# One hybrid decoder layer: SSD scan, windowed attention and gated feed-forward

A Trainium2 kernel in Tile, and a series of changes to it. Each change is traced through the code, then its result is given.

The kernel runs one layer over 1024 prompt tokens and 32 sample tokens: norm, projections, a convolution with an SSD scan, windowed attention with a key cache, an output projection and a gated feed-forward block. Most large products split each fp32 operand into two `F32R` parts, `hi` and `lo`, and add three matmuls in PSUM. SBUF is a stack of pools: `cp`, `hp` and `wp` stay open throughout, while `px`, `pc`, `p3`, `pa`, `pw` and `p1` are opened and closed by phase, the last two on the right side. Intermediate results pass between phases through DRAM tiles such as `kst_d` and `mix_d`. Generators stepped by `pipelined` and `merge` interleave the phases, and the order between engines follows from tracked reads and writes of tiles.

## The inputs

The reference program's inputs, by name, type and shape:

~~~text
x_prompt: float32 [1, 1024, 1024]
x_sample: float32 [1, 32, 1024]
cache_attn_k: float32 [1, 1, 512, 8, 64]
cache_attn_v: float32 [1, 1, 512, 8, 64]
state_ssm: float32 [1, 1, 8, 64, 128]
state_conv: float32 [1, 1, 3, 1024]
norm_mix_g: float32 [1, 1024]
w_in: float32 [1, 1024, 3080]
conv_w: float32 [1, 4, 1024]
conv_b: float32 [1, 1024]
dt_bias: float32 [1, 8]
a_log: float32 [1, 8]
d_skip: float32 [1, 8]
ssd_norm_g: float32 [1, 512]
q_norm_g: float32 [1, 64]
k_norm_g: float32 [1, 64]
rel_bias: float32 [1, 8, 257]
w_out: float32 [1, 1024, 1024]
norm_ffn_g: float32 [1, 1024]
w_gate: float32 [1, 1024, 2816]
w_up: float32 [1, 1024, 2816]
w_down: float32 [1, 2816, 1024]
~~~

## The kernel

This version passes the check below.

~~~python
from contextlib import ExitStack
import concourse.bass as bass
import concourse.tile as tile
from concourse import mybir
from concourse.masks import make_identity
F32 = mybir.dt.float32
F32R = mybir.dt.float32r
I32 = mybir.dt.int32
AF = mybir.ActivationFunctionType
ALU = mybir.AluOpType
AX = mybir.AxisListType
P = 128
NT = 1056
NK = NT + 512
NTILE = 8
SB = 1024
NS = 32
G3 = 352
NEG = -1e30
EPS = 1e-6
KB = 8
NF = 22
FC = 2
ZW = 264
def build(tc, a):
    nc = tc.nc
    PSUM = bass.MemoryType.PSUM
    DRAM = bass.MemoryType.DRAM
    top = ExitStack()
    def pool(name, bufs=1, space=None, stack=top, side=None):
        kw = dict(name=name, bufs=bufs)
        if space is not DRAM:
            kw["reuse_waits"] = "tile"
        if space is not None:
            kw["space"] = space
        if side is not None:
            kw["side"] = side
        return stack.enter_context(tc.tile_pool(**kw))
    cp = pool("cp")
    hp = pool("hp")
    wp = pool("wp")
    dr = pool("dr", space=DRAM)
    ps = pool("ps", space=PSUM)
    cnt = [0]
    def nm(s):
        cnt[0] += 1
        return f"{s}_{cnt[0]}"
    BUFS = {"mm": 2, "s": 2, "t": 2}
    def bank(tag, dt=F32):
        return ps.tile([P, 1024 if tag == "s" else 512], dt, tag=tag, bufs=BUFS[tag], name=nm("ps_" + tag))
    def pipelined(gens):
        gens = list(gens)
        live = []
        steps = []
        def step(g):
            if g is not None:
                live.insert(0, g)
            for x in list(live):
                try:
                    next(x)
                except StopIteration:
                    live.remove(x)
        for g in gens:
            steps.append(lambda g=g: step(g))
        return steps, lambda: [step(None) for _ in range(8) if live]
    def merge(*tracks):
        order = sorted(((k + 0.5) / len(tr), n, k) for n, tr in enumerate(tracks) for k in range(len(tr)))
        for _, n, k in order:
            tracks[n][k]()
    kst_d = dr.tile([8, P, NK], F32, name="kst_d")
    qst_d = dr.tile([P, 8, 2, NT], F32, name="qst_d")
    v_d = dr.tile([NT, 512], F32, name="v_d")
    bx_d = dr.tile([8, P, 384], F32, name="bx_d")
    tok_d = dr.tile([NT, 768], F32, name="tok_d")
    bc_d = dr.tile([P, 4, NT], F32, name="bc_d")
    z_d = dr.tile([NT, 512], F32, name="z_d")
    mix_d = dr.tile([2, 8, P, 4, 2, P], F32, name="mix_d")
    xa_d = dr.tile([SB, 1024], F32, name="xa_d")
    xb_d = dr.tile([SB, 1024], F32, name="xb_d")
    ident = cp.tile([P, P], F32, name="ident")
    make_identity(nc, ident)
    idr = cp.tile([P, P], F32R, name="idr")
    nc.vector.tensor_copy(idr, ident)
    xsT = cp.tile([P, KB, NS], F32, name="xsT")
    mixS = cp.tile([P, KB, NS], F32, name="mixS")
    x2s = cp.tile([P, 256], F32, name="x2s")
    def split_unit(src, eng=None, pl=wp, bufs=(3, 5, 5)):
        raw, hi, lo = (pl.tile([P, src.shape[-1]], dt, tag=tag, bufs=b, name=nm(tag))
                       for tag, dt, b in zip(("raw", "whi", "wlo"), (F32, F32R, F32R), bufs))
        nc.sync.dma_start(raw, src)
        nc.scalar.copy(out=hi, in_=raw)
        (eng or nc.gpsimd).tensor_tensor(lo, raw, hi, op=ALU.subtract)
        return raw, hi, lo
    def rsqrt(pl, ss, n, rows, cols):
        m = pl.tile([P, cols], F32, tag=f"rs_m{cols}", bufs=2, name=nm("rs_m"))
        r = pl.tile([P, cols], F32, tag=f"rs_r{cols}", bufs=2, name=nm("rs_r"))
        t = pl.tile([P, cols], F32, tag=f"rs_t{cols}", bufs=2, name=nm("rs_t"))
        m, r, t = m[:rows], r[:rows], t[:rows]
        nc.vector.tensor_scalar(m, ss, 1.0 / n, EPS, op0=ALU.mult, op1=ALU.add)
        ri = r.bitcast(I32)
        nc.vector.tensor_scalar(ri, m.bitcast(I32), 1, -1, op0=ALU.logical_shift_right, op1=ALU.bitwise_xor)
        nc.vector.tensor_scalar(ri, ri, 0x5F3759E0, None, op0=ALU.add)
        for _ in range(3):
            nc.vector.tensor_tensor(t, r, r, op=ALU.mult)
            nc.vector.scalar_tensor_tensor(t, t, -0.5, m, op0=ALU.mult, op1=ALU.mult)
            nc.vector.scalar_tensor_tensor(r, t, 1.5, r, op0=ALU.add, op1=ALU.mult)
        return r
    def bc3(v, n):
        return v.unsqueeze(2).broadcast_to([v.shape[0], v.shape[1], n])
    def mm3(ps_, lh, ll, rh, rl, start, stop):
        nc.tensor.matmul(ps_, lhsT=lh, rhs=rh, start=start, stop=False)
        nc.tensor.matmul(ps_, lhsT=lh, rhs=rl, start=False, stop=False)
        nc.tensor.matmul(ps_, lhsT=ll, rhs=rh, start=False, stop=stop)
    def feat_gemm(pb, wh, wl, rh, rl, j):
        c = slice(j * G3, (j + 1) * G3)
        for kb in range(KB):
            nc.tensor.matmul(pb[:, 0:G3], lhsT=wh[:, kb, :], rhs=rh[:, kb, c], start=(kb == 0), stop=False)
            nc.tensor.matmul(pb[:, 0:G3], lhsT=wh[:, kb, :], rhs=rl[:, kb, c], start=False, stop=False)
            nc.tensor.matmul(pb[:, 0:G3], lhsT=wl[:, kb, :], rhs=rh[:, kb, c], start=False, stop=(kb == KB - 1))
    def tok_gemm(units, pb, t, c0, n=256):
        c = slice(t * P, (t + 1) * P)
        for kb in range(KB):
            _, wh, wl = units[kb // 4]
            w = slice((kb % 4) * n, (kb % 4) * n + n)
            mm3(pb[:, c0:c0 + n], hT[:, kb, c], hL[:, kb, c], wh[:, w], wl[:, w], kb == 0, kb == KB - 1)
    def sample_rows(units, dst, n=256):
        pb = bank("t")
        for u, (raw, _, _) in enumerate(units):
            for g in range(4):
                nc.tensor.matmul(pb[32 * g:32 * g + 32, 0:n], lhsT=xsT[:, 4 * u + g, :],
                                 rhs=raw[:, g * n:(g + 1) * n], start=(u == 0), stop=(u == 1),
                                 tile_position=(0, 32 * g))
        nc.scalar.copy(out=dst, in_=pb[0:32, 0:n])
        for g in range(1, 4):
            nc.vector.tensor_tensor(dst, pb[32 * g:32 * g + 32, 0:n], dst, op=ALU.add)
    def norm_transpose(pl, x, rows, g, dhi, dlo, c0, raw=None, bufs=2):
        xn = pl.tile([P, 1024], F32, tag="xn", bufs=bufs, name=nm("xn"))
        ss = pl.tile([P, 1], F32, tag="ss1", bufs=2, name=nm("ss"))
        nc.scalar.activation(xn[:rows], x[:rows], AF.Square, accum_out=ss[:rows])
        r = rsqrt(pl, ss[:rows], 1024, rows, 1)
        nc.vector.scalar_tensor_tensor(xn[:rows], x[:rows], r, g[:rows], op0=ALU.mult, op1=ALU.mult)
        yield
        t = bank("s")
        for j in range(KB):
            c = 512 * (j // 4) + (j % 4) * rows
            nc.tensor.transpose(t[:, c:c + rows], xn[:rows, j * P:(j + 1) * P], ident[:rows, :rows])
        for q in range(2):
            tv = t[:, 512 * q:512 * q + 4 * rows].rearrange("p (j c) -> p j c", j=4)
            h = dhi[:, 4 * q:4 * q + 4, c0:c0 + rows]
            nc.scalar.copy(out=h, in_=tv)
            nc.vector.tensor_tensor(dlo[:, 4 * q:4 * q + 4, c0:c0 + rows], tv, h, op=ALU.subtract)
            if raw is not None:
                nc.vector.tensor_copy(raw[:, 4 * q:4 * q + 4, :], tv)
    hT = hp.tile([P, KB, NT], F32R, tag="hi", name="hT_hi")
    hL = hp.tile([P, KB, NT], F32R, tag="lo", name="hT_lo")
    stP = ExitStack()
    px = pool("px", bufs=2, stack=stP)
    gmix = px.tile([P, 1024], F32, name="gmix", bufs=1)
    TILES = (0, 8, 1, 2, 3, 4, 5, 6, 7)
    zu, zt_ = [None, None], [None, None]
    zs = [px.tile([NS, ZW], F32, tag="zs", bufs=2, name=nm("zs")) for _ in range(2)]
    def norm_tile(t):
        rows = P if t < 8 else NS
        x = px.tile([P, 1024], F32, tag="x", bufs=6, name=nm("x"))
        nc.sync.dma_start(x[:rows], a["xp"][t * P:(t + 1) * P] if t < 8 else a["xs"])
        if t == 0:
            nc.sync.dma_start(gmix, a["gmix"].partition_broadcast(P))
        yield
        yield from norm_transpose(px, x, rows, gmix, hT, hL, t * P, raw=xsT if t == 8 else None)
    def z_load(hs):
        zu[hs] = [split_unit(a["wq"][0, u]) if hs else split_unit(a["wz"][u], pl=px, bufs=(2, 2, 2)) for u in range(2)]
    def z_sample(hs):
        z = zs[hs][:, 0:256]
        sample_rows(zu[hs], zs[hs] if hs == 0 else z, ZW if hs == 0 else 256)
        if hs == 0:
            nc.vector.tensor_tensor(dtu[:NS, 8, :], zs[hs][:, 256:ZW], dtb[:NS], op=ALU.add)
        nc.scalar.activation(z, z, AF.Silu)
        nc.sync.dma_start(z_d[SB:NT, hs * 256:hs * 256 + 256], z)
    def z_tile(hs, t):
        pb = bank("mm")
        tok_gemm(zu[hs], pb, t, 0, ZW if hs == 0 else 256)
        if hs == 0:
            nc.vector.tensor_tensor(dtu[:, t, :], pb[:, 256:ZW], dtb, op=ALU.add)
        if t % 2 == 0:
            zt_[hs] = px.tile([P, 2, 256], F32, tag="zt", bufs=3, name=nm("zt"))
        nc.scalar.activation(zt_[hs][:, t % 2, :], pb[:, 0:256], AF.Silu)
        if t % 2:
            nc.sync.dma_start(
                z_d[(t - 1) * P:(t + 1) * P, hs * 256:hs * 256 + 256].rearrange("(t p) c -> p t c", p=P), zt_[hs])
    norms, norms_end = pipelined(norm_tile(t) for t in TILES)
    norms[0]()
    z_load(0)
    crow = cp.tile([P, 152], F32, name="crow")
    nc.sync.dma_start(crow, a["crow"].partition_broadcast(P))
    dtb, alog, dsk = crow[:, 0:8], crow[:, 8:16], crow[:, 16:24]
    gk = crow[:, 88:152]
    dtu = cp.tile([P, 9, 8], F32, name="dtu")
    nc.gpsimd.memset(dtu, 0.0)
    for st in norms[1:4]:
        st()
    z_sample(0)
    z_tile(0, 0)
    norms[4]()
    z_tile(0, 1)
    z_load(1)
    norms[5]()
    z_tile(0, 2)
    z_sample(1)
    z_tile(1, 0)
    z_tile(1, 1)
    norms[6]()
    z_tile(0, 3)
    z_tile(1, 2)
    norms[7]()
    z_tile(0, 4)
    z_tile(1, 3)
    norms[8]()
    z_tile(0, 5)
    z_tile(1, 4)
    norms_end()
    z_tile(0, 6)
    z_tile(1, 5)
    z_tile(0, 7)
    gq8 = cp.tile([P, 64], F32, name="gq8")
    nc.vector.tensor_scalar_mul(gq8, crow[:, 24:88], 0.125)
    cpk = cp.tile([P, 8, 8], F32, name="cpk")
    nc.sync.dma_start(cpk, a["cpk"])
    upper = cp.tile([P, P], F32, name="upper")
    nc.gpsimd.memset(upper, 1.0)
    nc.gpsimd.affine_select(out=upper, in_=upper, pattern=[[1, P]], compare_op=ALU.is_ge, fill=0.0, base=0,
                            channel_multiplier=-1)
    lowf = cp.tile([P, P], F32, name="lowf")
    nc.gpsimd.memset(lowf, 1.0)
    nc.gpsimd.affine_select(out=lowf, in_=lowf, pattern=[[-1, P]], compare_op=ALU.is_gt, fill=0.0, base=0,
                            channel_multiplier=1)
    lowr = cp.tile([P, P], F32R, name="lowr")
    nc.vector.tensor_copy(lowr, lowf)
    dt_all = cp.tile([P, 9, 8], F32, name="dt_all")
    dA = cp.tile([P, 9, 8], F32, name="dA")
    dAh = cp.tile([P, 9, 8], F32R, name="dAh")
    dAl = cp.tile([P, 9, 8], F32R, name="dAl")
    eq = cp.tile([P, 9, 8], F32, name="eq")
    de = cp.tile([P, 9, 8], F32, name="de")
    cd = cp.tile([P, 9, 8], F32, name="cd")
    rr = px.tile([8, 257], F32, name="rr", bufs=1)
    nc.sync.dma_start(rr, a["relr"])
    xe = px.tile([8, 384], F32, name="xe", bufs=1)
    nc.vector.memset(xe, 0.0)
    nc.vector.tensor_scalar(xe[:, 127:383], rr[:, 0:256], rr[:, 0:1], None, op0=ALU.subtract)
    def xbc_unit(cb):
        return split_unit(a["wx"][cb])
    xunits = [xbc_unit(0)]
    z_tile(1, 6)
    z_tile(1, 7)
    nc.sync.dma_start(bx_d, xe.unsqueeze(1).broadcast_to([8, P, 384]))
    stP.close()
    stX = ExitStack()
    pc = pool("pc", bufs=2, stack=stX)
    stR = ExitStack()
    p1 = pool("p1", bufs=2, stack=stR, side="right")
    def xbc_block(cb):
        _, wh, wl = xunits.pop(0)
        if cb < 7:
            xunits.append(xbc_unit(cb + 1))
        wh = wh.rearrange("p (k c) -> p k c", k=KB)
        wl = wl.rearrange("p (k c) -> p k c", k=KB)
        xr = pc.tile([P, NT + 6], F32, tag="xr", bufs=2, name=nm("xr"))
        nc.gpsimd.memset(xr[:, 0:3], 0.0)
        nc.gpsimd.tensor_copy(xr[:, 3 + SB:6 + SB], cpk[:, cb, 5:8])
        for j in range(3):
            pb = bank("mm")
            feat_gemm(pb, wh, wl, hT, hL, j)
            e = min((j + 1) * G3, SB)
            nc.scalar.copy(out=xr[:, 3 + j * G3:3 + e], in_=pb[:, 0:e - j * G3])
            if e < (j + 1) * G3:
                nc.scalar.copy(out=xr[:, 6 + SB:6 + NT], in_=pb[:, e - j * G3:G3])
        nc.sync.dma_start(a["o_cp"][:, cb, :], xr[:, SB:SB + 3])
        nc.sync.dma_start(a["o_cs"][:, cb, :], xr[:, NT + 3:NT + 6])
        xc = pc.tile([P, NT + 3], F32, tag="xc", bufs=2, name=nm("xc"))
        nc.vector.tensor_scalar(xc, xr[:, 0:NT + 3], cpk[:, cb, 0:1], cpk[:, cb, 4:5], op0=ALU.mult, op1=ALU.add)
        for tap in range(1, 4):
            nc.vector.scalar_tensor_tensor(xc, xr[:, tap:tap + NT + 3], cpk[:, cb, tap:tap + 1], xc, op0=ALU.mult,
                                           op1=ALU.add)
        nc.scalar.activation(xc, xc, AF.Silu)
        if cb >= 4:
            nc.sync.dma_start(bc_d[:, cb - 4, 0:SB], xc[:, 0:SB])
            nc.sync.dma_start(bc_d[:, cb - 4, SB:NT], xc[:, SB + 3:NT + 3])
        yield
        if cb < 6:
            for q in range(3):
                n = 4 if q < 2 else 1
                rows = P if q < 2 else NS
                tb = bank("t")
                for j in range(n):
                    c0 = (4 * q + j) * P if q < 2 else SB + 3
                    nc.tensor.transpose(tb[:rows, j * P:(j + 1) * P], xc[:, c0:c0 + rows], ident)
                tt = pc.tile([P, 4, P], F32, tag="tk", bufs=2, name=nm("tk"))
                nc.scalar.copy(out=tt[:rows, 0:n, :], in_=tb[:rows, 0:n * P].rearrange("p (j c) -> p j c", j=n))
                r0 = 512 * q
                nc.sync.dma_start(
                    tok_d[r0:r0 + n * rows, cb * P:(cb + 1) * P].rearrange("(j p) c -> p j c", p=rows),
                    tt[:rows, 0:n, :])
    def dt_block():
        yield
        ones = pc.tile([P, P], F32, name="ones", bufs=1)
        nc.vector.memset(ones, 1.0)
        u = dtu
        na = pc.tile([P, 9, 8], F32, tag="dtn", bufs=1, name="dtn")
        nc.vector.scalar_tensor_tensor(na, u, -1.0, u, op0=ALU.mult, op1=ALU.min)
        e = pc.tile([P, 9, 8], F32, tag="dte", bufs=1, name="dte")
        nc.scalar.activation(e, na, AF.Exp)
        w1 = pc.tile([P, 9, 8], F32, tag="dtw", bufs=1, name="dtw")
        nc.vector.tensor_scalar(w1, e, 1.0, None, op0=ALU.add)
        ln = pc.tile([P, 9, 8], F32, tag="dtl", bufs=1, name="dtl")
        nc.scalar.activation(ln, w1, AF.Ln)
        nc.vector.tensor_scalar(na, w1, -1.0, None, op0=ALU.add)
        nc.vector.tensor_tensor(e, e, na, op=ALU.subtract)
        nc.vector.reciprocal(w1, w1)
        nc.vector.tensor_tensor(e, e, w1, op=ALU.mult)
        nc.vector.tensor_tensor(ln, ln, e, op=ALU.add)
        nc.vector.memset(dt_all, 0.0)
        for sl in ((slice(0, P), slice(0, 8)), (slice(0, NS), slice(8, 9))):
            nc.vector.scalar_tensor_tensor(dt_all[sl], u[sl], 0.0, ln[sl], op0=ALU.max, op1=ALU.add)
        ea = pc.tile([P, 8], F32, tag="ea", bufs=1, name="ea")
        nc.scalar.activation(ea, alog, AF.Exp)
        nc.vector.scalar_tensor_tensor(dA, dt_all, -1.0, ea.unsqueeze(1).broadcast_to([P, 9, 8]), op0=ALU.mult,
                                       op1=ALU.mult)
        nc.vector.tensor_copy(dAh, dA)
        nc.vector.tensor_tensor(dAl, dA, dAh, op=ALU.subtract)
        tb = bank("t")
        dAf = dA.rearrange("p t h -> p (t h)")
        for j, m in enumerate((upper, lowf, ones)):
            nc.tensor.matmul(tb[:, j * 72:(j + 1) * 72], lhsT=m, rhs=dAf, start=True, stop=True)
        for j, o in enumerate((eq, de, cd)):
            nc.scalar.activation(o.rearrange("p t h -> p (t h)"), tb[:, j * 72:(j + 1) * 72], AF.Exp)
    def cache_keys(hd):
        raw = pc.tile([P, 512], F32, tag="ck", bufs=2, name=nm("ck"))
        nc.sync.dma_start(raw[0:64], a["ckT"][hd])
        nc.sync.dma_start(raw[64:128], a["ckT"][hd])
        yield
        k = pc.tile([P, 512], F32R, tag="ckr", bufs=2, name=nm("ckr"))
        nc.scalar.copy(out=k, in_=raw)
        nc.vector.tensor_tensor(k[64:128], raw[64:128], k[64:128], op=ALU.subtract)
        nc.sync.dma_start(kst_d[hd, :, NT:NK], k.bitcast(F32))
    def xbc_step(cb):
        ck = cache_keys(cb)
        next(ck)
        yield from xbc_block(cb)
        yield from ck
    blocks, blocks_end = pipelined([xbc_step(0), dt_block()] + [xbc_step(cb) for cb in range(1, 8)])
    for st in blocks:
        st()
    def qk_pair(raw, tp, rows, g, hs, is_k):
        nt = raw.shape[1]
        r3 = raw.rearrange("p t h d -> p (t h) d")
        sq = p1.tile([P, 512], F32, tag="sq", bufs=1, name=nm("sq"))
        s3 = sq[:rows, 0:nt * 256].rearrange("p (h d) -> p h d", d=64)
        nc.scalar.activation(s3, r3, AF.Square)
        ss = p1.tile([P, 8], F32, tag="ss8", name=nm("ss8"))
        nc.vector.tensor_reduce(ss[:rows, 0:4 * nt], s3, axis=AX.X, op=ALU.add)
        r = rsqrt(p1, ss[:rows, 0:4 * nt], 64, rows, 4 * nt)
        nc.vector.tensor_tensor(r3, r3, bc3(r, 64), op=ALU.mult)
        nc.vector.tensor_tensor(r3, r3, g[:rows].unsqueeze(1).broadcast_to([rows, 4 * nt, 64]), op=ALU.mult)
        hc = slice(hs * 256, hs * 256 + 256)
        if is_k:
            if nt == 1:
                nc.sync.dma_start(a["o_ks"][:, hc], raw.rearrange("p t h d -> p (t h d)"))
            elif tp >= 2:
                nc.sync.dma_start(a["o_kp"][(tp - 2) * 256:(tp - 1) * 256, hc].rearrange("(t p) c -> p t c", p=P),
                                  raw.rearrange("p t h d -> p t (h d)"))
        il = p1.tile([P, 8, 2, 64], F32R, tag="il", name=nm("il"))
        nc.scalar.copy(out=il[:rows, 0:4 * nt, 0, :], in_=r3)
        nc.vector.tensor_tensor(il[:rows, 0:4 * nt, 1, :], r3, il[:rows, 0:4 * nt, 0, :], op=ALU.subtract)
        yield
        st = p1.tile([P, 4, 2 * P], F32R, tag="st", name=nm("st"))
        sf = st.bitcast(F32)
        hd = slice(4 * hs, 4 * hs + 4)
        for k in range(nt):
            tb = bank("t", F32R)
            for j in range(4):
                nc.tensor.transpose(tb[:, j * rows:(j + 1) * rows],
                                    il[:rows, 4 * k + j, :, :].rearrange("p a d -> p (a d)"), idr[:rows, :rows])
            tv = tb[:, 0:4 * rows].rearrange("p (j c) -> p j c", j=4)
            nc.scalar.copy(out=st[:, :, k * rows:(k + 1) * rows], in_=tv)
        c0, n = (2 * tp * P, 2 * P) if nt == 2 else (SB, NS)
        if is_k:
            nc.sync.dma_start(kst_d[hd, :, c0:c0 + n].rearrange("h p c -> p h c"), sf[:, :, 0:n])
        else:
            nc.sync.dma_start(qst_d[:, hd, 0, c0:c0 + n], sf[:, :, 0:n])
            nc.sync.dma_start(qst_d[0:64, hd, 1, c0:c0 + n], sf[64:128, :, 0:n])
            nc.sync.dma_start(qst_d[64:128, hd, 1, c0:c0 + n], sf[0:64, :, 0:n])
    class Slot:
        def __init__(self, hs, kind):
            self.hs, self.kind = hs, kind
        def load(self):
            self.rs = p1.tile([NS, 1, 4, 64], F32, tag="smp", bufs=2, name=nm("smp"))
            self.units = [split_unit(a["wq"][1 + 3 * self.hs + self.kind, u]) for u in range(2)]
            sample_rows(self.units, self.rs.rearrange("p t h d -> p (t h d)"))
        def piece(self, tp):
            hs, kind = self.hs, self.kind
            hc = slice(hs * 256, hs * 256 + 256)
            if tp == 4:
                rw, rows = self.rs, NS
            else:
                pb = bank("mm")
                for k in range(2):
                    tok_gemm(self.units, pb, 2 * tp + k, 256 * k)
                rw, rows = p1.tile([P, 2, 4, 64], F32, tag="raw", name=nm("rw")), P
                nc.scalar.copy(out=rw.rearrange("p t h d -> p (t h d)"), in_=pb)
            if tp == 2 and self.next:
                self.next.load()
            if kind:
                yield from qk_pair(rw, tp, rows, gk if kind == 1 else gq8, hs, kind == 1)
                return
            rf = rw.rearrange("p t h d -> p t (h d)")
            if tp == 4:
                nc.sync.dma_start(v_d[SB:NT, hc], rf[:, 0, :])
                nc.sync.dma_start(a["o_vs"][:, hc], rf[:, 0, :])
            else:
                pt_ = "(t p) c -> p t c"
                nc.sync.dma_start(v_d[tp * 256:(tp + 1) * 256, hc].rearrange(pt_, p=P), rf)
                if tp >= 2:
                    nc.sync.dma_start(a["o_vp"][(tp - 2) * 256:(tp - 1) * 256, hc].rearrange(pt_, p=P), rf)
    slots = [Slot(hs, kind) for hs in range(2) for kind in range(3)]
    for n, sl in enumerate(slots):
        sl.next = slots[n + 1] if n < 5 else None
    slots[0].load()
    pieces, pieces_end = pipelined(sl.piece(tp) for sl in slots for tp in (4, 0, 1, 2, 3))
    pieces[0]()
    blocks_end()
    stX.close()
    stS = ExitStack()
    p3 = pool("p3", bufs=2, stack=stS)
    gssd = p3.tile([P, 512], F32, name="gssd", bufs=1)
    nc.sync.dma_start(gssd, a["gssd"].partition_broadcast(P))
    def v3(x_):
        return x_.rearrange("p (h d) -> p h d", h=8)
    def ssd_chunk(c):
        rows = P if c < 8 else NS
        xb = p3.tile([P, 768], F32, tag="xb", name=nm("xb"))
        bc = p3.tile([P, 4, P], F32, tag="bc", name=nm("bc"))
        zz = p3.tile([P, 512], F32, tag="zz", name=nm("zz"))
        if c == 8:
            nc.gpsimd.memset(xb, 0.0)
            nc.gpsimd.memset(bc, 0.0)
            nc.gpsimd.memset(zz, 0.0)
        nc.sync.dma_start(xb[:rows], tok_d[c * P:c * P + rows])
        nc.sync.dma_start(bc[:, :, 0:rows], bc_d[:, :, c * P:c * P + rows])
        nc.sync.dma_start(zz[:rows], z_d[c * P:c * P + rows])
        xs = xb[:, 0:512]
        dms = []
        for d in (dAh, dAl):
            for g in range(2):
                dm = p3.tile([P, 4, P], F32R, tag="dm", bufs=4, name=nm("dm"))
                nc.gpsimd.tensor_tensor(dm, upper.unsqueeze(1).broadcast_to([P, 4, P]),
                                        bc3(d[:, c, 4 * g:4 * g + 4], P), op=ALU.mult)
                dms.append(dm)
        yield
        sg = bank("s")
        for w in range(2):
            for g in range(2):
                nc.tensor.matmul(sg[:, g * 512:(g + 1) * 512], lhsT=lowr,
                                 rhs=dms[2 * w + g].rearrange("p h q -> p (h q)"), start=(w == 0), stop=(w == 1))
        e = p3.tile([P, 8, P], F32, tag="e", name=nm("e"))
        nc.scalar.activation(e.rearrange("p h q -> p (h q)"), sg, AF.Exp)
        gb = bank("t")
        for g in range(2):
            nc.tensor.matmul(gb[:, g * P:(g + 1) * P], lhsT=bc[:, g, :], rhs=bc[:, 2 + g, :], start=True, stop=True)
        gm = p3.tile([P, 2, P], F32, tag="gm", bufs=1, name=nm("gm"))
        nc.vector.tensor_tensor(gm, gb[:, 0:256].rearrange("p (g q) -> p g q", g=2),
                                upper.unsqueeze(1).broadcast_to([P, 2, P]), op=ALU.mult)
        for g in range(2):
            eg = e[:, 4 * g:4 * g + 4, :]
            (nc.vector if g else nc.gpsimd).tensor_tensor(eg, eg, gm[:, g, :].unsqueeze(1).broadcast_to([P, 4, P]), op=ALU.mult)
        xdt = p3.tile([P, 512], F32, tag="xdt", name=nm("xdt"))
        nc.vector.tensor_tensor(v3(xdt), v3(xs), bc3(dt_all[:, c, :], 64), op=ALU.mult)
        xde = p3.tile([P, 512], F32, tag="xde", bufs=1, name=nm("xde"))
        nc.gpsimd.tensor_tensor(v3(xde), v3(xdt), bc3(de[:, c, :], 64), op=ALU.mult)
        xd = p3.tile([P, 512], F32, tag="xd", name=nm("xd"))
        nc.gpsimd.tensor_tensor(v3(xd), v3(xs), bc3(dsk, 64), op=ALU.mult)
        yield
        if c == 8:
            st_in = p3.tile([P, 512], F32, tag="h", name=nm("h"))
            nc.sync.dma_start(st_in, a["h0T"])
        else:
            st_in = states[c - 1]
        sb = bank("s")
        for g in range(2):
            nc.tensor.matmul(sb[:, g * 256:(g + 1) * 256], lhsT=xb[:, 512 + g * P:512 + (g + 1) * P],
                             rhs=xde[:, g * 256:(g + 1) * 256], start=True, stop=True)
        y = p3.tile([P, 512], F32, tag="y", name=nm("y"))
        st_out = p3.tile([P, 512], F32, tag="h", name=nm("h"))
        states[c] = st_out
        if st_in is None:
            nc.vector.tensor_copy(st_out, sb[:, 0:512])
        else:
            for g in range(2):
                nc.tensor.matmul(sb[:, 512 + g * 256:512 + (g + 1) * 256], lhsT=bc[:, 2 + g, :],
                                 rhs=st_in[:, g * 256:(g + 1) * 256], start=True, stop=True)
            nc.vector.tensor_tensor(v3(st_out), v3(st_in), bc3(cd[:, c, :], 64), op=ALU.mult)
            nc.vector.tensor_tensor(st_out, sb[:, 0:512], st_out, op=ALU.add)
            nc.vector.tensor_tensor(v3(y), v3(sb[:, 512:1024]), bc3(eq[:, c, :], 64), op=ALU.mult)
            nc.vector.tensor_tensor(xd, y, xd, op=ALU.add)
        if c >= 7:
            nc.sync.dma_start(a["o_sp" if c == 7 else "o_ss"], st_out)
        yield
        yb = bank("t")
        for h in range(8):
            nc.tensor.matmul(yb[:, h * 64:(h + 1) * 64], lhsT=e[:, h, :], rhs=xdt[:, h * 64:(h + 1) * 64],
                             start=True, stop=True)
        nc.vector.tensor_tensor(y, yb, xd, op=ALU.add)
        nc.vector.tensor_tensor(y, y, zz, op=ALU.mult)
        ss = p3.tile([P, 1], F32, tag="ssy", name=nm("ssy"))
        nc.scalar.activation(xd, y, AF.Square, accum_out=ss)
        r = rsqrt(p3, ss, 512, P, 1)
        nc.vector.scalar_tensor_tensor(y, y, r, gssd, op0=ALU.mult, op1=ALU.mult)
        yield
        tb = bank("t")
        for j in range(4):
            nc.tensor.transpose(tb[:, j * rows:(j + 1) * rows], y[:rows, j * P:(j + 1) * P], ident[:rows, :rows])
        tv = tb[:, 0:4 * rows].rearrange("p (j c) -> p j c", j=4)
        if c == 8:
            nc.vector.tensor_copy(mixS[:, 0:4, :], tv)
        else:
            yt = p3.tile([P, 4, 2, P], F32R, tag="yt", bufs=1, name=nm("yt"))
            nc.scalar.copy(out=yt[:, :, 0, :], in_=tv)
            nc.vector.tensor_tensor(yt[:, :, 1, :], tv, yt[:, :, 0, :], op=ALU.subtract)
            nc.sync.dma_start(mix_d[0, c], yt.bitcast(F32))
    states = {-1: None}
    chunks, chunks_end = pipelined(ssd_chunk(c) for c in range(9))
    merge(pieces[1:20], chunks + [lambda: None])
    chunks_end()
    stS.close()
    stA = ExitStack()
    pa = pool("pa", bufs=2, stack=stA)
    def load_pair(pair):
        ks, kc, bias = [], [], []
        vcol = slice(pair * P, (pair + 1) * P)
        for h in range(2):
            hd = 2 * pair + h
            k = pa.tile([P, NT], F32R, tag="k", bufs=3, name=nm("k"))
            nc.sync.dma_start(k.bitcast(F32), kst_d[hd, :, 0:NT])
            b = pa.tile([P, 256], F32, tag="bias", bufs=3, name=nm("bias"))
            nc.sync.dma_start(b, bass.AP(bx_d.tensor, bx_d.offset + hd * P * 384 + 127, [[383, P], [1, 256]]))
            nc.gpsimd.memset(b[0:64, 192:256], NEG)
            ks.append(k)
            bias.append(b)
        v = pa.tile([P, 8, P], F32, tag="v", bufs=2, name=nm("v"))
        nc.sync.dma_start(v, v_d[0:SB, vcol].rearrange("(t p) c -> p t c", p=P))
        return ks, v, bias
    def load_cache(pair):
        kc = []
        vcol = slice(pair * P, (pair + 1) * P)
        for h in range(2):
            k = pa.tile([P, 512], F32R, tag="kc", bufs=2, name=nm("kc"))
            nc.sync.dma_start(k.bitcast(F32), kst_d[2 * pair + h, :, NT:NK])
            kc.append(k)
        vc = pa.tile([P, 4, P], F32, tag="vc", bufs=1, name=nm("vc"))
        nc.sync.dma_start(vc, a["cv"][:, vcol].rearrange("(t p) c -> p t c", p=P))
        vn = pa.tile([NS, P], F32, tag="vn", bufs=1, name=nm("vn"))
        nc.sync.dma_start(vn, v_d[SB:NT, vcol])
        return kc, vc, vn
    def attn_unit(i, pair, pd):
        ks, v, bias = pd
        nq = P if i < 8 else NS
        lo = max(0, i - 4) if i < 8 else 0
        nb = i + 1 - lo if i < 8 else 5
        nkeys = [P] * nb
        if i == 8:
            nkeys[4] = NS
            kc, vc, vn = cache[pair]
            vs = [vc[:, j, :] for j in range(4)] + [vn]
            nears = [[(kc[h][:, 384:512], 0), (ks[h][:, SB:NT], P)] for h in range(2)]
            fars = [kc[h][:, 0:384] for h in range(2)]
        else:
            vs = [v[:, lo + j, :] for j in range(nb)]
        off = [sum(nkeys[:j]) for j in range(nb + 1)]
        ntot = off[nb]
        nnear = min(2, nb)
        nf = off[nb - nnear]
        nn = ntot - nf
        bcol = P if nb == 1 else 0
        if i < 8:
            b0 = lo * P
            nears = [[(ks[h][:, b0 + nf:b0 + ntot], 0)] for h in range(2)]
            fars = [ks[h][:, b0:b0 + nf] for h in range(2)]
        qt = pa.tile([P, 2, 2, P], F32R, tag="q", bufs=2, name=nm("q"))
        nc.sync.dma_start(qt.bitcast(F32)[:, :, :, 0:nq], qst_d[:, 2 * pair:2 * pair + 2, :, i * P:i * P + nq])
        prs, pts = [], []
        for h in range(2):
            sp = bank("s")
            c0 = 512 - nf
            if nf:
                for w in range(2):
                    nc.tensor.matmul(sp[:nq, c0:512], lhsT=qt[:, h, w, 0:nq], rhs=fars[h], start=(w == 0),
                                     stop=(w == 1))
            for kk, o in nears[h]:
                for w in range(2):
                    nc.tensor.matmul(sp[:nq, 512 + o:512 + o + kk.shape[1]], lhsT=qt[:, h, w, 0:nq], rhs=kk,
                                     start=(w == 0), stop=(w == 1))
            pr = pa.tile([P, 640], F32, tag="pr", bufs=4, name=nm("pr"))
            st_ = pa.tile([P, 8], F32, tag="st8", bufs=4, name=nm("st8"))
            if 4 <= i < 8:
                nc.vector.memset(sp[64:128, c0:c0 + 64], NEG)
            near = sp[:nq, 512:512 + nn]
            m0 = NEG
            if nf:
                m0 = st_[:nq, 3:4]
                nc.vector.tensor_reduce(m0, sp[:nq, c0:512], axis=AX.X, op=ALU.max)
            nc.vector.tensor_tensor_reduce(out=near, in0=near, in1=bias[h][:nq, bcol:bcol + nn], scale=1.0, scalar=m0,
                                           op0=ALU.add, op1=ALU.max, accum_out=st_[:nq, 4:5])
            nc.vector.tensor_scalar(st_[:nq, 0:1], st_[:nq, 4:5], -1.0, None, op0=ALU.mult)
            nc.scalar.activation(pr[:nq, 0:ntot], sp[:nq, c0:512 + nn], AF.Exp, bias=st_[:nq, 0:1],
                                 accum_out=st_[:nq, 1:2])
            nc.vector.reciprocal(st_[:nq, 2:3], st_[:nq, 1:2])
            nc.vector.tensor_scalar(pr[:nq, 0:ntot], pr[:nq, 0:ntot], st_[:nq, 2:3], None, op0=ALU.mult)
            prs.append(pr)
        yield
        n4 = min(nb, 4)
        for h in range(2):
            tb = bank("t")
            for j in range(n4):
                nc.tensor.transpose(tb[:nkeys[j], j * nq:(j + 1) * nq], prs[h][:nq, off[j]:off[j + 1]],
                                    ident[:nq, :nq])
            pt = pa.tile([P, 512], F32, tag="pt", bufs=4, name=nm("pt"))
            nc.scalar.copy(out=pt[:, 0:n4 * nq], in_=tb[:, 0:n4 * nq])
            pts.append(pt)
        if nb > 4:
            last = bank("t")
            for h in range(2):
                nc.tensor.transpose(last[:nkeys[4], h * nq:(h + 1) * nq], prs[h][:nq, off[4]:off[5]], ident[:nq, :nq])
        if nb > 4:
            pl_ = pa.tile([P, 256], F32, tag="ptl", bufs=2, name=nm("ptl"))
            nc.vector.tensor_copy(pl_[:nkeys[4], 0:2 * nq], last[:nkeys[4], 0:2 * nq])
        yield
        ob = bank("t")
        for j in range(nb):
            for h in range(2):
                rhs = pts[h][:nkeys[j], j * nq:(j + 1) * nq] if j < 4 else pl_[:nkeys[j], h * nq:(h + 1) * nq]
                nc.tensor.matmul(ob[64 * h:64 * h + 64, 0:nq], lhsT=vs[j][:nkeys[j], 64 * h:64 * h + 64], rhs=rhs,
                                 start=(j == 0), stop=(j == nb - 1), tile_position=(0, 64 * h))
        if i == 8:
            nc.vector.tensor_copy(mixS[:, 4 + pair, :], ob[:, 0:nq])
        else:
            ot = pa.tile([P, 2, P], F32R, tag="ot", bufs=2, name=nm("ot"))
            nc.scalar.copy(out=ot[:, 0, :], in_=ob[:, 0:P])
            nc.vector.tensor_tensor(ot[:, 1, :], ob[:, 0:P], ot[:, 0, :], op=ALU.subtract)
            nc.sync.dma_start(mix_d[1, i, :, pair], ot.bitcast(F32))
    wunits = [[], []]
    wsum = [None, None]
    def wout_unit(half, j):
        if j == 0:
            wsum[half] = bank("t")
        pb = wsum[half]
        wunits[half].append(split_unit(a["wo"][4 * half + j]))
        raw = wunits[half][j][0]
        for g in range(4):
            nc.tensor.matmul(pb[32 * g:32 * g + 32, 0:256], lhsT=mixS[:, 4 * half + j, :],
                             rhs=raw[:, g * 256:(g + 1) * 256], start=(j == 0), stop=(j == 3),
                             tile_position=(0, 32 * g))
        if j == 3:
            nc.vector.tensor_tensor(x2s, pb[:, 0:256], x2s, op=ALU.add)
    def wout_tile(half, t):
        units = wunits[half]
        m = pw.tile([P, 4, 2, P], F32R, tag="mx", bufs=2, name=nm("mx"))
        nc.sync.dma_start(m.bitcast(F32), mix_d[half, t])
        rows = slice(t * P, (t + 1) * P)
        x = pw.tile([P, 1024], F32, tag="x2", bufs=2, name=nm("x2"))
        nc.sync.dma_start(x, (xa_d if half else a["xp"])[rows])
        pbs = [bank("mm") for _ in range(2)]
        order = [(n, j) for n in range(2) for j in range(4)]
        if t in (0, 7):
            order = [(n, j) for j in range(4) for n in range(2)]
        for n, j in order:
            _, wh, wl = units[j]
            w = slice(n * 512, n * 512 + 512)
            mm3(pbs[n], m[:, j, 0, :], m[:, j, 1, :], wh[:, w], wl[:, w], j == 0, j == 3)
        for n in range(2):
            w = slice(n * 512, n * 512 + 512)
            nc.vector.tensor_tensor(x[:, w], pbs[n], x[:, w], op=ALU.add)
        nc.sync.dma_start((xb_d if half else xa_d)[rows], x)
        return x
    ORDER = (0, 1, 2, 3, 8, 4, 5, 6, 7)
    data, cache = {}, {}
    def unit(i, pair):
        if i == 0 and pair == 0:
            data[0] = load_pair(0)
        if i == 1:
            cache[pair] = load_cache(pair)
        if i == 6 and pair < 3:
            data[pair + 1] = load_pair(pair + 1)
        yield from attn_unit(i, pair, data[pair])
    units, units_end = pipelined(unit(i, pair) for pair in range(4) for i in ORDER)
    merge(pieces[20:] + [pieces_end], units[:12])
    stR.close()
    stW = ExitStack()
    pw = pool("pw", bufs=2, stack=stW, side="right")
    nc.sync.dma_start(x2s, a["xs4"])
    gffn = pw.tile([P, 1024], F32, name="gffn", bufs=1)
    nc.sync.dma_start(gffn, a["gffn"].partition_broadcast(P))
    fT = hp.tile([P, KB, NT], F32R, tag="hi", name="fT_hi")
    fL = hp.tile([P, KB, NT], F32R, tag="lo", name="fT_lo")
    def sample_norm():
        tmp = pw.tile([P, 1024], F32, tag="x2", bufs=2, name="x2S")
        g4, xn = tmp[:, 0:256], tmp[:, 256:512]
        sel = tmp[:, 512:640].rearrange("p (g q) -> p g q", g=4)
        for g in range(4):
            nc.sync.dma_start(g4[32 * g:32 * g + 32], a["gffn"][:, g * 256:(g + 1) * 256].partition_broadcast(NS))
        s32 = pw.tile([P, 32], F32, name="s32", bufs=1)
        nc.vector.tensor_tensor(s32, ident[:, 0:32], ident[:, 32:64], op=ALU.add)
        nc.vector.tensor_tensor(s32, s32, ident[:, 64:96], op=ALU.add)
        nc.vector.tensor_tensor(s32, s32, ident[:, 96:128], op=ALU.add)
        nc.vector.tensor_copy(sel, s32.unsqueeze(1).broadcast_to([P, 4, 32]))
        ssS = pw.tile([P, 1], F32, name="ssS", bufs=1)
        nc.scalar.activation(xn, x2s, AF.Square, accum_out=ssS)
        tb = bank("t")
        nc.tensor.matmul(tb[:, 0:1], lhsT=sel.rearrange("p g q -> p (g q)"), rhs=ssS, start=True, stop=True)
        rS = rsqrt(pw, tb[:, 0:1], 1024, P, 1)
        nc.vector.scalar_tensor_tensor(xn, x2s, rS, g4, op0=ALU.mult, op1=ALU.mult)
        tb = bank("t")
        for b in range(2):
            nc.tensor.transpose(tb[:, b * P:(b + 1) * P], xn[:, b * P:(b + 1) * P], ident)
        for b in range(2):
            tv = tb[:, b * P:(b + 1) * P].rearrange("p (g q) -> p g q", g=4)
            h = fT[:, b::2, SB:NT]
            nc.scalar.copy(out=h, in_=tv)
            nc.vector.tensor_tensor(fL[:, b::2, SB:NT], tv, h, op=ALU.subtract)
    def first_half():
        for j in range(4):
            wout_unit(0, j)
    def tail_tile(t):
        if t == 0:
            for j in range(4):
                wout_unit(1, j)
            sample_norm()
        x = wout_tile(1, t)
        yield from norm_transpose(pw, x, P, gffn, fT, fL, t * P, bufs=1)
    tails, tails_end = pipelined(tail_tile(t) for t in range(8))
    merge([first_half] + [lambda t=t: wout_tile(0, t) for t in range(8)], units[12:29])
    for n in range(7):
        units[29 + n]()
    units_end()
    for st in tails:
        st()
    tails_end()
    stA.close()
    stW.close()
    yp = pool("yp")
    p5 = pool("p5", bufs=2)
    acc_ = yp.tile([P, 8, 1024], F32, name="yacc")
    nc.sync.dma_start(acc_, xb_d.rearrange("(t p) c -> p t c", p=P))
    seq = []
    for f in range(NF):
        seq += [("g", f), ("u", f)]
        if f % FC == FC - 1:
            seq += [("d", g) for g in range(f - FC + 1, f + 1)]
    ready = {}
    def unit_of(kind, f):
        k = seq.index((kind, f))
        for nxt in seq[k:k + 3]:
            if nxt not in ready:
                src = a["wd"][nxt[1]] if nxt[0] == "d" else a["wgu"][nxt[1], "gu".index(nxt[0])]
                ready[nxt] = split_unit(src, nc.vector)
        return ready[(kind, f)]
    def gate_up(f, which, done):
        _, wh, wl = unit_of("gu"[which], f)
        wh = wh.rearrange("p (k c) -> p k c", k=KB)
        wl = wl.rearrange("p (k c) -> p k c", k=KB)
        for j in range(3):
            pb = bank("mm")
            feat_gemm(pb, wh, wl, fT, fL, j)
            done(pb[:, 0:G3], slice(j * G3, (j + 1) * G3))
    def act_block(f):
        act = p5.tile([P, NT], F32, tag="act", bufs=2, name=nm("act"))
        gate_up(f, 0, lambda pb, c: nc.scalar.activation(act[:, c], pb, AF.Silu))
        gate_up(f, 1, lambda pb, c: nc.vector.tensor_tensor(act[:, c], pb, act[:, c], op=ALU.mult))
        hi = p5.tile([P, SB], F32R, tag="ahi", bufs=4, name=nm("ahi"))
        lo = p5.tile([P, SB], F32R, tag="alo", bufs=4, name=nm("alo"))
        sm = p5.tile([P, NS], F32, tag="asm", bufs=4, name=nm("asm"))
        nc.scalar.copy(out=hi, in_=act[:, 0:SB])
        nc.vector.tensor_tensor(lo, act[:, 0:SB], hi, op=ALU.subtract)
        nc.vector.tensor_copy(sm, act[:, SB:NT])
        return hi, lo, sm
    def down(chunk, last):
        nfc = len(chunk)
        ws = [unit_of("d", f) for f, _ in chunk]
        pb = bank("t")
        for k, (f, (_, _, sm)) in enumerate(chunk):
            for g in range(4):
                nc.tensor.matmul(pb[32 * g:32 * g + 32, 0:256], lhsT=sm, rhs=ws[k][0][:, g * 256:(g + 1) * 256],
                                 start=(k == 0), stop=(k == nfc - 1), tile_position=(0, 32 * g))
        nc.vector.tensor_tensor(x2s, pb[:, 0:256], x2s, op=ALU.add)
        for t in range(8):
            c = slice(t * P, (t + 1) * P)
            pb = bank("s")
            for n in range(2):
                w = slice(n * 512, (n + 1) * 512)
                for k, (f, (hi, lo, _)) in enumerate(chunk):
                    _, wh, wl = ws[k]
                    mm3(pb[:, w], hi[:, c], lo[:, c], wh[:, w], wl[:, w], k == 0, k == nfc - 1)
            nc.vector.tensor_tensor(acc_[:, t, :], pb, acc_[:, t, :], op=ALU.add)
            if last:
                nc.sync.dma_start(a["o_yp"][c], acc_[:, t, :])
        if last:
            nc.sync.dma_start(a["o_ys"], x2s)
    chunk = []
    for f in range(NF):
        chunk.append((f, act_block(f)))
        if len(chunk) == FC or f == NF - 1:
            down(chunk, f == NF - 1)
            chunk = []
    top.close()
_OUTS = [
    ("o_yp", (1024, 1024)), ("o_ys", (128, 256)), ("o_kp", (512, 512)), ("o_vp", (512, 512)), ("o_sp", (128, 512)),
    ("o_cp", (128, 8, 3)), ("o_ks", (32, 512)), ("o_vs", (32, 512)), ("o_ss", (128, 512)), ("o_cs", (128, 8, 3)),
]
def layout_in(i):
    import numpy as np
    c = np.ascontiguousarray
    w = i["w_in"][0].reshape(8, 128, 3080)
    o = {}
    o["xp"] = i["x_prompt"][0]
    o["xs"] = i["x_sample"][0]
    o["xs4"] = i["x_sample"][0].reshape(32, 4, 256).transpose(1, 0, 2).reshape(128, 256)
    half = lambda s: w[:, :, s:s + 256].reshape(2, 4, 128, 256).transpose(0, 2, 1, 3).reshape(2, 128, 1024)
    z, v, k, q = 0, 2568, 2056, 1544
    wz = np.concatenate([w[:, :, z:z + 256], w[:, :, 1536:1544]], axis=2)
    o["wz"] = wz.reshape(2, 4, 128, ZW).transpose(0, 2, 1, 3).reshape(2, 128, 4 * ZW)
    o["wq"] = np.stack([half(z + 256)] + [half(s + 256 * h) for h in range(2) for s in (v, k, q)])
    o["wx"] = w[:, :, 512:1536].reshape(8, 128, 8, 128).transpose(2, 1, 0, 3).reshape(8, 128, 1024)
    o["wo"] = i["w_out"][0].reshape(8, 128, 1024)
    gu = np.stack([i["w_gate"][0], i["w_up"][0]])
    o["wgu"] = gu.reshape(2, 8, 128, 22, 128).transpose(3, 0, 2, 1, 4).reshape(22, 2, 128, 1024)
    o["wd"] = i["w_down"][0].reshape(22, 128, 1024)
    o["cpk"] = np.concatenate([i["conv_w"][0], i["conv_b"], i["state_conv"][0, 0]]).T.reshape(8, 128, 8).transpose(1, 0, 2)
    o["crow"] = np.concatenate([i["dt_bias"][0], i["a_log"][0], i["d_skip"][0], i["q_norm_g"][0], i["k_norm_g"][0]])[None]
    o["gssd"] = i["ssd_norm_g"]
    o["gmix"] = i["norm_mix_g"]
    o["gffn"] = i["norm_ffn_g"]
    o["relr"] = i["rel_bias"][0][:, ::-1]
    o["ckT"] = i["cache_attn_k"][0, 0].transpose(1, 2, 0)
    o["cv"] = i["cache_attn_v"][0, 0].reshape(512, 512)
    o["h0T"] = i["state_ssm"][0, 0].transpose(2, 0, 1).reshape(128, 512)
    return {k: c(v) for k, v in o.items()}
def layout_out(r):
    g = lambda k: r[k]
    ssm = lambda x: x.reshape(128, 8, 64).transpose(1, 2, 0)[None, None]
    conv = lambda x: x.transpose(2, 1, 0).reshape(1, 1, 3, 1024)
    out = (
        g("o_yp")[None],
        g("o_ys").reshape(4, 32, 256).transpose(1, 0, 2).reshape(1, 32, 1024),
        g("o_kp").reshape(1, 1, 512, 8, 64), g("o_vp").reshape(1, 1, 512, 8, 64),
        ssm(g("o_sp")), conv(g("o_cp")),
        g("o_ks").reshape(1, 1, 32, 8, 64), g("o_vs").reshape(1, 1, 32, 8, 64),
        ssm(g("o_ss")), conv(g("o_cs")),
    )
    import numpy as np
    return tuple(np.ascontiguousarray(x) for x in out)
def kernel(**inputs):
    import numpy as np
    import concourse.bacc as bacc
    from concourse.bass_utils import run_bass_kernel_spmd
    ins = layout_in({k: np.asarray(v) for k, v in inputs.items()})
    nc = bacc.Bacc("TRN2", target_bir_lowering=False, num_devices=1)
    arrays, aps = {}, {}
    for k, v in ins.items():
        arrays[f"in_{k}_dram"] = v
        aps[k] = nc.dram_tensor(f"in_{k}_dram", v.shape, mybir.dt.from_np(v.dtype), kind="ExternalInput").ap()
    for n, (k, shape) in enumerate(_OUTS):
        aps[k] = nc.dram_tensor(f"out_{n}_dram", shape, F32, kind="ExternalOutput").ap()
    with tile.TileContext(nc) as tc:
        build(tc, aps)
    r = run_bass_kernel_spmd(nc, [arrays], core_ids=[0])
    return layout_out({k: r.results[0][f"out_{n}_dram"] for n, (k, _) in enumerate(_OUTS)})
~~~

## The check

Each version is built for the chip and then run in the instruction-level simulator with its race detector on. The run must end, and the outputs must be finite and agree with the reference within bounds. A version can fail by a data race (a PSUM bank conflict among them), a semaphore race, a deadlock, NaN or inf, wrong values, a read of memory that it has not written, or a refusal by the build. The simulator fills memory that was never written with NaN and refuses most reads of bytes that still belong to an earlier tile. Tile gives a tile its slot at its first write; tiles of one tag take their slots in the order in which the code first writes them, while other ready work may be reordered; a deadlock over slots is found when the kernel is built.

## Change 1, to the kernel above

~~~diff
--- before.py
+++ after.py
@@ -168,7 +168,7 @@
         yield
         yield from norm_transpose(px, x, rows, gmix, hT, hL, t * P, raw=xsT if t == 8 else None)
     def z_load(hs):
-        zu[hs] = [split_unit(a["wq"][0, u]) if hs else split_unit(a["wz"][u], pl=px, bufs=(2, 2, 2)) for u in range(2)]
+        zu[hs] = [split_unit(a["wz"][u] if hs == 0 else a["wq"][0, u]) for u in range(2)]
     def z_sample(hs):
         z = zs[hs][:, 0:256]
         sample_rows(zu[hs], zs[hs] if hs == 0 else z, ZW if hs == 0 else 256)
~~~

The change takes the `wz` weight units of `z_load(0)` from pool `wp` with its default buffer counts, where they had two-buffer tags in `px`. Two things are to be checked: whether the `raw`, `whi` and `wlo` slots of `wp` are released in an order that lets every later `split_unit` proceed, and whether `wp`, with slots sized for 1056 columns, leaves room for every pool opened beside it.

The first five units through `wp` are `wz` 0 and 1, `wq[0]` 0 and 1, and `wx[0]`. `whi` and `wlo` have five slots, so these need no release. `raw` has three: the fourth and fifth units take slots whose last reader is `z_sample(0)`, which stands before `z_load(1)`. `wx[1]` takes the `whi` and `wlo` slots of `wz` 0, last read in `z_tile(0, 7)`, also earlier in the code. No circle arises there.

A `wz` unit has 4 × 264 = 1056 columns, 4,224 bytes, and a tag's slots take its largest tile. The 13 slots of `wp` become 54,912 bytes. With `cp` 9,056, `hp` 67,584 and `p1` 25,024, tiles padded to 32 bytes, 156,576 are taken. Of 224 KiB less 16 KiB scratch, 212,992 bytes, no more than 56,416 remain.

`p3` needs 55 KiB for its large tags and 256 bytes for its small ones, 56,576: at least 160 too many. `pa`, 57,344 bytes beside the same pools, would not fit either, but `p3` is opened first and is refused.

Verdict: the build refuses it.

Result: the version was refused by the build.

~~~text
ValueError: Not enough space for pool "p3" with 55.25 kb per partition, max_allocated=0 in MemoryType.SB. There was 54.9375 kb per partition left
  Pool allocated at kernel.py:38
  line 872, in kernel: build(tc, aps)
  line 812, in build: top.close()
~~~

## Change 2, to the kernel above

~~~diff
--- before.py
+++ after.py
@@ -141,11 +141,12 @@
         nc.vector.scalar_tensor_tensor(xn[:rows], x[:rows], r, g[:rows], op0=ALU.mult, op1=ALU.mult)
         yield
         t = bank("s")
-        for j in range(KB):
-            c = 512 * (j // 4) + (j % 4) * rows
-            nc.tensor.transpose(t[:, c:c + rows], xn[:rows, j * P:(j + 1) * P], ident[:rows, :rows])
         for q in range(2):
-            tv = t[:, 512 * q:512 * q + 4 * rows].rearrange("p (j c) -> p j c", j=4)
+            tq = t[:, 512 * q:512 * q + 4 * rows]
+            for j in range(4):
+                nc.tensor.transpose(tq[:, j * rows:(j + 1) * rows], xn[:rows, (4 * q + j) * P:(4 * q + j + 1) * P],
+                                    ident[:rows, :rows])
+            tv = tq.rearrange("p (j c) -> p j c", j=4)
             h = dhi[:, 4 * q:4 * q + 4, c0:c0 + rows]
             nc.scalar.copy(out=h, in_=tv)
             nc.vector.tensor_tensor(dlo[:, 4 * q:4 * q + 4, c0:c0 + rows], tv, h, op=ALU.subtract)
~~~

The change splits the eight transposes of `norm_transpose` into two groups of four, each followed by its own copies into `dhi`, `dlo` and `raw`. Two things are to be checked: whether the second group's writes to `t` stay in a different PSUM bank from the one the first group's copies read, and whether `tq` and the `xn` slices address the same blocks as before for 128 and 32 rows.

`t` is a `bank("s")` tile of 1024 fp32 columns, 4,096 bytes, so it spans two 2 KiB banks. Group 0 writes columns from 0 up to 4 × `rows`, 512 at the largest; group 1 starts at 512. While ScalarE and VectorE read group 0, the second group's transposes write only the second bank of `t`. The Trainium skill, page "PSUM — Partial Sum Buffer", states that accesses to different banks do not collide. Within a group, the copies read what the four transposes wrote, the subtraction reads `h`, and accesses of different engines to one bank of a tile are serialised, so tracked dependencies order all of them. Each column is written once, so nothing accumulates.

`tq` begins at 512·`q`, and its slice `j` lies at 512·`q` + `j`·`rows`. The removed line, for block 4·`q` + `j`, gives that same column, and the `xn` slice starts at (4·`q` + `j`)·128. For 128 rows, the last block goes from `xn` 896–1023 to columns 896–1023; for 32 rows, to 608–639. `tv` covers exactly the four written pieces, which land in blocks 4·`q` to 4·`q` + 3 of `dhi` and `dlo`.

Verdict: it passes the check.

Result: the version passed the check.

## Change 3, to the kernel above

~~~diff
--- before.py
+++ after.py
@@ -144,13 +144,12 @@
         for j in range(KB):
             c = 512 * (j // 4) + (j % 4) * rows
             nc.tensor.transpose(t[:, c:c + rows], xn[:rows, j * P:(j + 1) * P], ident[:rows, :rows])
-        for q in range(2):
-            tv = t[:, 512 * q:512 * q + 4 * rows].rearrange("p (j c) -> p j c", j=4)
-            h = dhi[:, 4 * q:4 * q + 4, c0:c0 + rows]
-            nc.scalar.copy(out=h, in_=tv)
-            nc.vector.tensor_tensor(dlo[:, 4 * q:4 * q + 4, c0:c0 + rows], tv, h, op=ALU.subtract)
-            if raw is not None:
-                nc.vector.tensor_copy(raw[:, 4 * q:4 * q + 4, :], tv)
+        tv = t.rearrange("p (q c) -> p q c", q=2)[:, :, 0:4 * rows].rearrange("p q (j c) -> p q j c", j=4)
+        h, l = (d[:, :, c0:c0 + rows].rearrange("p (q j) c -> p q j c", q=2) for d in (dhi, dlo))
+        nc.scalar.copy(out=h, in_=tv)
+        nc.vector.tensor_tensor(l, tv, h, op=ALU.subtract)
+        if raw is not None:
+            nc.vector.tensor_copy(raw.rearrange("p (q j) c -> p q j c", q=2), tv)
     hT = hp.tile([P, KB, NT], F32R, tag="hi", name="hT_hi")
     hL = hp.tile([P, KB, NT], F32R, tag="lo", name="hT_lo")
     stP = ExitStack()
~~~

The change replaces the two per-half evacuations of `t` in `norm_transpose` with single instructions that cover both halves through four-dimensional views. Two things are to be checked: whether the views `tv`, `h`, `l` and the rearranged `raw` pair the same elements for 128 and 32 rows, and whether one ScalarE or VectorE instruction can carry these patterns and read across both PSUM banks of `t`.

In `tv`, element (`q`, `j`, `c`) lies at column 512·`q` + `j`·`rows` + `c` of `t`, where the transpose of block 4·`q` + `j` wrote it. `h` and `l` split the eight blocks as `(q j)` with `q=2`, so the same triple means block 4·`q` + `j`, column `c0` + `c`. For 128 rows `tv` takes all 512 columns of each half; for 32 rows it takes columns 0–127 and 512–639, all written. `raw` is `xsT`, with eight blocks of 32 columns, and is passed only for the 32-row tile, so its split matches too.

Beyond the partition, `tv` has three dimensions, with steps 512, `rows` and 1. A `tensor_tensor` takes three 3-D patterns, and an operand's general layout has four. The Trainium skill, page "Advanced Engine Details and Errata", states that one instruction may read multiple PSUM banks. The subtraction has one PSUM input, `tv`, and one SBUF input, `h`. All eight transposes precede the copy that reads their columns, and the subtraction needs that copy's `h`; the `raw` copy reads the same banks, and accesses of different engines to one bank of a tile are serialised, so dependencies order each step.

Verdict: it passes the check.

Result: the version passed the check.
